# A change to a kernel

A Trainium2 kernel in raw Bass. Each change is traced through the code before it is run; then its result is given, and at the end why.

## The inputs

From the reference program:

~~~python
D_MODEL = 1024
BATCH = 1
SEQ = 2048
DEPTH = 2
CHUNK = 64
Q_BLOCK = 128
ROPE_THETA = 10000.0
EPS = 1e-6
DIFF_HEADS = 4
DIFF_HEAD_DIM = 64
DIFF_V_DIM = 2 * DIFF_HEAD_DIM
DIFF_QK = DIFF_HEADS * 2 * DIFF_HEAD_DIM
DIFF_WIDTH = DIFF_HEADS * DIFF_V_DIM
POOL_WINDOWS = (2, 4, 8, 16)
POOL_GROUPS = len(POOL_WINDOWS)
POOL_WIDTH = D_MODEL // 2
POOL_GROUP_DIM = POOL_WIDTH // POOL_GROUPS
AB_WIDTH = DIFF_WIDTH + POOL_WIDTH
AB_IN = 2 * DIFF_QK + DIFF_WIDTH + POOL_WIDTH + AB_WIDTH
SWA_HEADS = 16
SWA_KV_HEADS = 2
SWA_GROUP = SWA_HEADS // SWA_KV_HEADS
SWA_HEAD_DIM = 64
SWA_WIDTH = SWA_HEADS * SWA_HEAD_DIM
SWA_KV = SWA_KV_HEADS * SWA_HEAD_DIM
SWA_WINDOW = 128
WINDOW_CHUNKS = SWA_WINDOW // CHUNK
C_IN = SWA_WIDTH + 2 * SWA_KV + SWA_WIDTH
N_EVEN = (DEPTH + 1) // 2
N_ODD = DEPTH // 2
kernel_name = "hybrid_diffattn_pool_swa_sandwich"
_drawn_inputs = setup_inputs
def setup_inputs(seed: int = 0) -> dict:
    key = jax.random.key(seed)
    ks = jax.random.split(key, 12)
    f32 = jnp.float32
    nrm = lambda k, shape, s: jax.random.normal(k, shape, f32) * s
    return {
        "x": nrm(ks[0], (BATCH, SEQ, D_MODEL), 1.0),
        "norm_pre": 1.0 + nrm(ks[1], (DEPTH, D_MODEL), 0.05),
        "norm_post": 1.0 + nrm(ks[2], (DEPTH, D_MODEL), 0.05),
        "ab_w_in": nrm(ks[3], (N_EVEN, D_MODEL, AB_IN), D_MODEL ** -0.5),
        "ab_w_out": nrm(ks[4], (N_EVEN, AB_WIDTH, D_MODEL), AB_WIDTH ** -0.5),
        "diff_lambda": nrm(ks[5], (N_EVEN, 4, DIFF_HEAD_DIM), 0.1),
        "diff_subln": 1.0 + nrm(ks[6], (N_EVEN, DIFF_V_DIM), 0.05),
        "pool_w": nrm(ks[7], (N_EVEN, POOL_GROUPS, POOL_GROUP_DIM, POOL_GROUP_DIM), POOL_GROUP_DIM ** -0.5),
        "pool_scale": 1.0 + nrm(ks[8], (N_EVEN, POOL_WIDTH), 0.1),
        "c_w_in": nrm(ks[9], (N_ODD, D_MODEL, C_IN), D_MODEL ** -0.5),
        "c_w_out": nrm(ks[10], (N_ODD, SWA_WIDTH, D_MODEL), SWA_WIDTH ** -0.5),
        "c_sinks": nrm(ks[11], (N_ODD, SWA_HEADS), 0.5),
    }
def setup_inputs(seed=0):
    import zlib
    import numpy as np
    out = dict(_drawn_inputs(seed))
    spreads = {}
    factors = {'c_sinks': 8.0}
    for name, (base, spread) in spreads.items():
        noise = np.random.default_rng([zlib.crc32(name.encode()), seed]).standard_normal(out[name].shape)
        drawn = base * np.exp(spread * noise) if base else spread * noise
        out[name] = __import__('jax').numpy.asarray(drawn.astype(out[name].dtype))
    for name, factor in factors.items():
        out[name] = (out[name] * factor).astype(out[name].dtype)
    return out
~~~

## The kernel

This version passes the check below. Parts that the changes do not touch are left out, as marked.

~~~python
from contextlib import ExitStack
import numpy as np
import concourse.bass as bass
from concourse import mybir
F32 = mybir.dt.float32
F32R = mybir.dt.float32r
ALU = mybir.AluOpType
ACT = mybir.ActivationFunctionType
AX = mybir.AxisListType
P = 128
SEQ = 2048
DM = 1024
KT = DM // P
TT = SEQ // P
SB = 512
NSB = SEQ // SB
EPS = 1e-6
ROPE_THETA = 10000.0
HEADS0 = 4
HD = 64
QK0, V0, U0 = 512, 512, 512
G0 = {"q": 0, "k": 4, "v": 8, "u": 12, "gate": 16}
G1 = {"q": 0, "k": 8, "v": 9, "gate": 10}
NG0, NG1 = 24, 18
WINDOWS = (2, 4, 8, 16)
LAMBDA_INIT = 0.2
PARTS0 = [(1, "query", "query"), (1, "query", "query"), (2, "rope", "rope"), (4, "plain", "plain"), (4, "silu", "silu")]
PARTS1 = [(4, "query", "query"), (1, "rope", "plain"), (4, "silu", "silu")]
def rope_tables():
    inv = (ROPE_THETA ** (-np.arange(0, HD, 2) / HD)).astype(np.float32)
    ang = np.arange(SEQ, dtype=np.float32)[None, :] * inv[:, None]
    cos, sin = np.cos(ang), np.sin(ang)
    return (np.ascontiguousarray(np.concatenate([cos, cos, cos, cos])),
            np.ascontiguousarray(np.concatenate([sin, -sin, sin, -sin])))
def pool_edge():
    t = np.zeros((P, len(WINDOWS), 16), np.float32)
    for g, w in enumerate(WINDOWS):
        t[:, g, :] = (np.float32(1.0) / np.minimum(np.arange(1, 17), w).astype(np.float32))[None, :]
    return t
class Core:
    def __init__(self):
        self.spent = []
    def semaphore(self, nc, ctx, name):
        made = ctx.enter_context(nc.semaphore(name))
        self.spent.append(made)
        return made
    def clear_spent(self, nc):
# ... lines 48 to 55 stand in the diff
def phase_constants(nc, c, a):
    with ExitStack() as ctx:
        lam_in = ctx.enter_context(nc.sbuf_tensor("lam_in", [P, 4, HD], F32))
        lam_prod = ctx.enter_context(nc.sbuf_tensor("lam_prod", [P, 2, HD], F32))
        lam_sum = ctx.enter_context(nc.sbuf_tensor("lam_sum", [P, 2], F32))
        lam_exp = ctx.enter_context(nc.sbuf_tensor("lam_exp", [P, 2], F32))
        subln_in = ctx.enter_context(nc.sbuf_tensor("subln_in", [P, 1], F32))
        loaded = c.semaphore(nc, ctx, ("const_loaded"))
        zeroed = c.semaphore(nc, ctx, ("const_zeroed"))
        step = c.semaphore(nc, ctx, ("const_step"))
        exped = c.semaphore(nc, ctx, ("const_exped"))
        block = ctx.enter_context(nc.Block())
        @block.sync
        def _(sp):
            sp.dma_start(lam_in[:], a["diff_lambda"].rearrange("a n d -> a (n d)").to_broadcast([P, 4 * HD])
                         ).then_inc(loaded, 16)
            sp.dma_start(subln_in[:], a["diff_subln"].rearrange("a p -> p a")).then_inc(loaded, 16)
            sp.dma_start(c.pool_scale[:], a["pool_scale"].rearrange("a (g p) -> p (a g)", p=P),
                         allow_slow_non_contiguous=True).then_inc(loaded, 16)
            sp.dma_start(c.sinks[:], a["c_sinks"].to_broadcast([P, 16])).then_inc(loaded, 16)
            sp.wait_ge(loaded, 64)
        @block.gpsimd
        def _(pool):
            pool.memset(c.ident[:], 0.0).then_inc(zeroed, 1)
            pool.memset(c.ones[:], 1.0)
            pool.memset(c.eps[:], EPS)
            pool.memset(c.mask_q[:].bitcast(F32), 0.0).then_inc(zeroed, 1)
            pool.memset(c.mask_k[:].bitcast(F32), 0.0).then_inc(zeroed, 1)
            pool.memset(c.mask_all[:].bitcast(F32), 0.0).then_inc(zeroed, 1)
            pool.wait_ge(zeroed, 4)
            pool.memset(c.mask_q[0:1, 0:HD].bitcast(F32), 1.0)
            pool.memset(c.mask_all[0:1, :].bitcast(F32), 1.0)
            pool.memset(c.mask_k[0:1, :].bitcast(F32), -2.0 ** 120)
            pool.affine_select(out=c.ident[:], in_=c.ident[:], compare_op=ALU.not_equal, fill=1.0, base=0,
                               pattern=[[-1, P]], channel_multiplier=1).then_inc(zeroed, 1)
        @block.vector
        def _(dve):
            dve.memset(c.lower[0:HD, :], 0.0)
            dve.memset(c.lower[HD:P, :], 1.0)
            dve.wait_ge(loaded, 64)
            dve.tensor_tensor(lam_prod[:], lam_in[:, 0:4:2], lam_in[:, 1:4:2], ALU.mult).then_inc(step, 1)
            dve.wait_ge(step, 1)
            dve.reduce_sum(lam_sum[:], lam_prod[:], AX.X).then_inc(step, 1)
            dve.tensor_scalar(c.subln[:], subln_in[:], 1.0 - LAMBDA_INIT, None, ALU.mult)
            dve.memset(c.lam[:, 0:1], 1.0)
            dve.wait_ge(exped, 1)
            dve.scalar_tensor_tensor(c.lam[:, 1:2], lam_exp[:, 1:2], LAMBDA_INIT, lam_exp[:, 0:1],
                                     ALU.subtract, ALU.subtract).then_inc(step, 1)
            dve.wait_ge(step, 3)
        @block.scalar
        def _(act):
            act.wait_ge(step, 2)
            act.activation(lam_exp[:], lam_sum[:], ACT.Exp).then_inc(exped, 1)
def in_projection(nc, name, c, w, hn_hi, hn_lo, parts, out, load=None, norm=None):
    NX = 4
    SIDE = SB // P
    groups = sum(2 * n for n, _, _ in parts)
    w_groups = w.rearrange("(k p) n -> p k n", p=P)
    with ExitStack() as ctx:
        def sb(nm, shape, dt=F32):
            return ctx.enter_context(nc.sbuf_tensor(f"{name}_{nm}", shape, dt))
        def sem(nm):
            return c.semaphore(nc, ctx, (f"{name}_{nm}"))
        cos, sin = sb("cos", [P, SEQ]), sb("sin", [P, SEQ])
        w_raw = [sb(f"w_raw{b}", [P, KT, P]) for b in range(2)]
# ... lines 121 to 132 left out
            scaled, turned, tile_hi, tile_lo = sem("scaled"), sem("turned"), sem("tile_hi"), sem("tile_lo")
            def side_bank(t, h):
                return c.bank[4 + 2 * (t % 2) + h][:]
            def hn_cols(t, h):
                return slice(None), slice(4 * h, 4 * h + 4), slice(t * P, (t + 1) * P)
        def halves(s):
            return [slice(at, at + SB // 2) for at in (s * SB, s * SB + SB // 2)]
        tables = sem("tables_loaded")
        hn_loaded = [sem(f"hn_loaded{s}") for s in range(NSB)]
        hn_hi_ready = [sem(f"hn_hi_ready{s}") for s in range(NSB)]
        hn_split = [sem(f"hn_split{s}") for s in range(NSB)]
        w_loaded = [sem(f"w_loaded{b}") for b in range(2)]
        hi_ready = [sem(f"w_hi_ready{b}") for b in range(2)]
        lo_ready = [sem(f"w_lo_ready{b}") for b in range(2)]
        product = [sem(f"product{b}") for b in range(2)]
        bank_free = [sem(f"bank_free{b}") for b in range(2)]
        roped = sem("roped")
        stored = [sem(f"stored{s}") for s in range(NSB)]
        block = ctx.enter_context(nc.Block())
        def walk(eng, step, first=0):
            done, ropes = 0, 0
            for at, (pairs, even, odd) in enumerate(parts):
                looped = pairs - 1 if at == len(parts) - 1 else pairs
                turned = [kind in ("query", "rope") for kind in (even, odd)]
                per = sum(turned)
                def pair(i, last):
                    for b, kind in enumerate((even, odd)):
                        m = done // 2 + i
                        r = ropes + per * i + (b if turned[0] else 0)
                        step(2 * m + b, m, b, r, kind, last)
                if looped == 1:
                    pair(0, False)
                else:
                    with eng.Fori(0, looped) as i:
                        pair(i, False)
                if looped < pairs:
                    pair(looped, True)
                done += 2 * pairs
                ropes += per * pairs
        @block.sync
        def _(sp):
            for s in range(NSB):
                sp.sem_inc(stored[s], 16)
            def load_w(n, b):
                sp.dma_start(w_raw[b][:], w_groups[:, :, bass.ds(n * P, P)]).then_inc(w_loaded[b], 16)
            def load_x(t):
                sp.dma_start(x[t % NX][:], x_tiles[t]).then_inc(x_loaded[t % NX], 16)
            if norm:
                load_x(0)
                sp.dma_start(gain[:], bcast_row(norm[1], DM)).then_inc(gain_loaded, 16)
# ... lines 183 to 190 stand in the diff
                    for half in range(SB // SD):
                        tok = slice(s * SB + half * SD, s * SB + (half + 1) * SD)
# ... lines 193 to 198 stand in the diff
                load_x(t)
                if t == NX:
                    sp.dma_start(cos[:], c.rope_cos).then_inc(tables, 16)
                    sp.dma_start(sin[:], c.rope_sin).then_inc(tables, 16)
            if not norm:
                sp.dma_start(cos[:], c.rope_cos).then_inc(tables, 16)
                sp.dma_start(sin[:], c.rope_sin).then_inc(tables, 16)
            def step(n, m, b, r, kind, last):
                if not last:
                    sp.wait_ge(lo_ready[b], m + 1)
                    load_w(n + 2, b)
                for s in range(NSB):
                    if kind in ("query", "rope"):
                        sp.wait_ge(roped, 4 * r + s + 3)
                    else:
                        sp.wait_ge(bank_free[b], 4 * m + s + 5)
                    sp.dma_start(out[n, :, s * SB:(s + 1) * SB], stage[s][:]).then_inc(stored[s], 16)
            walk(sp, step)
            for s in range(NSB):
                sp.wait_ge(stored[s], 16 * (groups + 1))
        @block.scalar
        def _(act):
            for b in range(2):
                act.sem_inc(bank_free[b], NSB)
            def split(m, b):
                act.wait_ge(w_loaded[b], 16 * (m + 1))
                act.activation(w_hi[b][:], w_raw[b][:], ACT.Copy).then_inc(hi_ready[b], 1)
            def square(t):
                act.wait_ge(x_loaded[t % NX], 16 * (t // NX + 1))
                act.activation(hn_lo[:, :, (TT - 1) * P:], x[t % NX][:].rearrange("p (k n) -> p k n", n=P),
                               ACT.Square, accum_out=ss[:, t:t + 1]).then_inc(stat, 1)
            def logarithm(t):
                act.wait_ge(stat, 2 * t + 1)
                act.activation(ln[:, t:t + 1], ss[:, t:t + 1], ACT.Ln, bias=c.eps[:], scale=1.0 / DM).then_inc(stat, 1)
            def reciprocal_root(t):
                act.wait_ge(stat, 2 * t + 2)
                act.activation(rstd[:, t:t + 1], ln[:, t:t + 1], ACT.Exp, scale=-0.5).then_inc(rstd_ready, 1)
            def side_hi(t, h):
                if h == 0:
                    act.wait_ge(turned, t + 1)
                hi = act.activation(hn_hi[hn_cols(t, h)], side_bank(t, h).rearrange("p (k n) -> p k n", k=4), ACT.Copy)
                if h == 1:
                    hi.then_inc(tile_hi, 1)
            if norm:
                act.preload_act_table_set("natural_log_exp_and_others")
                for t in range(-2, TT):
                    if t + 2 < TT:
                        square(t + 2)
                    if t >= 0:
                        side_hi(t, 0)
                    if t + 2 < TT:
                        logarithm(t + 2)
                    if t >= 0:
                        side_hi(t, 1)
                    if t + 2 < TT:
# ... lines 254 to 261 stand in the diff
                    act.wait_ge(hn_loaded[s], 16 * SB // SD)
                    for tok in halves(s):
# ... lines 264 to 269 stand in the diff
                    if kind not in ("query", "rope"):
                        act.wait_ge(product[b], 4 * m + s + 1)
                        act.wait_ge(stored[s], 16 * (n + 1))
                        act.activation(stage[s][:], c.bank[4 * b + s][:],
                                       ACT.Silu if kind == "silu" else ACT.Copy).then_inc(bank_free[b], 1)
                if not last:
                    act.wait_ge(product[b], 4 * m + 4)
                    split(m + 1, b)
            walk(act, step)
        @block.gpsimd
        def _(pool):
            pool.sem_inc(roped, 2)
            def split(m, b):
                pool.wait_ge(hi_ready[b], m + 1)
                pool.tensor_tensor(w_lo[b][:], w_raw[b][:], w_hi[b][:].bitcast(F32), ALU.subtract
                                   ).then_inc(lo_ready[b], 1)
            split(0, 0)
            split(0, 1)
            def step(n, m, b, r, kind, last):
                if kind in ("query", "rope"):
                    for s in range(NSB):
                        pool.wait_ge(bank_free[b], 4 * m + s + 5)
                        pool.wait_ge(stored[s], 16 * (n + 1))
                        pool.tensor_tensor(stage[s][:], direct[s % 2][:], rotated[s % 2][:], ALU.add
                                           ).then_inc(roped, 1)
                if not last:
                    split(m + 1, b)
            walk(pool, step)
        @block.vector
        def _(dve):
            if load is not None:
                for s in range(NSB):
                    for n, tok in enumerate(halves(s)):
                        dve.wait_ge(hn_hi_ready[s], n + 1)
                        dve.tensor_tensor(hn_lo[:, :, tok], hn_lo[:, :, tok].bitcast(F32), hn_hi[:, :, tok].bitcast(F32),
                                          ALU.subtract).then_inc(hn_split[s], 1)
            def scale(t):
                dve.wait_ge(rstd_ready, t + 1)
                dve.scalar_tensor_tensor(x[t % NX][:], x[t % NX][:], rstd[:, t:t + 1], gain[:], ALU.mult, ALU.mult
                                         ).then_inc(scaled, 1)
            def side_lo(t):
                dve.wait_ge(tile_hi, t + 1)
                for h in range(2):
                    lo = dve.tensor_tensor(hn_lo[hn_cols(t, h)], side_bank(t, h).rearrange("p (k n) -> p k n", k=4),
                                           hn_hi[hn_cols(t, h)].bitcast(F32), ALU.subtract)
                lo.then_inc(tile_lo, 1)
            if norm:
                dve.wait_ge(gain_loaded, 16)
                scale(0)
                scale(1)
# ... lines 320 to 348 left out
        @block.tensor
        def _(pe):
            def turn(t):
                pe.wait_ge(scaled, t + 1)
                if t >= 2:
                    pe.wait_ge(tile_lo, t - 1)
                for k in range(KT):
                    tr = pe.transpose(side_bank(t, k // 4)[:, (k % 4) * P:(k % 4 + 1) * P],
                                      x[t % NX][:, k * P:(k + 1) * P], c.ident[:])
                tr.then_inc(turned, 1)
            if norm:
                for t in range(SIDE + 2):
                    turn(t)
            def step(n, m, b, r, kind, last):
                first = norm is not None and isinstance(n, int) and n == 0
                pe.wait_ge(lo_ready[b], m + 1)
                for s in range(NSB):
                    if first:
                        pe.wait_ge(tile_lo, SIDE * (s + 1))
                    if load is not None:
                        pe.wait_ge(hn_split[s], 2)
                    pe.wait_ge(bank_free[b], 4 * m + s + 1)
                    tok = slice(s * SB, (s + 1) * SB)
                    for k in range(KT):
                        bank = c.bank[4 * b + s][:]
                        pe.matmul(bank, w_hi[b][:, k], hn_hi[:, k, tok], start=(k == 0), stop=False)
                        pe.matmul(bank, w_hi[b][:, k], hn_lo[:, k, tok], start=False, stop=False)
                        mm = pe.matmul(bank, w_lo[b][:, k], hn_hi[:, k, tok], start=False, stop=(k == KT - 1))
                    mm.then_inc(product[b], 1)
                    if first:
                        for t in range(SIDE * (s + 1) + 2, min(SIDE * (s + 2) + 2, TT)):
                            turn(t)
            walk(pe, step)
def differential_attention(nc, c, proj, o_out):
# ... lines 383 to 404 left out
    with ExitStack() as ctx:
        def sb(name, shape, dt=F32):
            return ctx.enter_context(nc.sbuf_tensor("da_" + name, shape, dt))
        def sem(name):
            return c.semaphore(nc, ctx, ("da_" + name))
# ... lines 410 to 452 left out
        block = ctx.enter_context(nc.Block())
# ... lines 454 to 458 left out
        @block.sync
        def _(sp):
# ... lines 461 to 492 left out
        @block.gpsimd
        def _(pool):
            with pool.Fori(0, 2) as i:
                def split(g):
                    h, j, r = g // 8, g % 8, g % 2
                    tok = slice(j * 2 * P, (j + 1) * 2 * P)
                    pool.wait_ge(split_hi, STEPS * i + g + 1)
                    pool.tensor_tensor(q_lo[r][:], raw_q[r][:], q_hi[r][:].bitcast(F32), ALU.subtract)
                    pool.tensor_tensor(k_stack[h][:, :, tok], raw_k[r][:], k_take[r][:], ALU.subtract
                                       ).then_inc(split_lo, 1)
                split(0)
                for u in range(UNITS + 1):
                    if u % 2 == 0 and u // 2 + 1 < STEPS:
                        split(u // 2 + 1)
                    if u >= 1:
                        v = u - 1
                        pool.wait_ge(weighted, UNITS * i + v + 1)
                        pool.sem_inc(pool_passed, 1)
                        for n, (at, keys) in enumerate(chunks(v)):
                            first, other = probs[v % 3][:, 0, at:at + keys], probs[v % 3][:, 1, at:at + keys]
                            scaled = pool.tensor_scalar(other, other, weight[v % 2][:, 1, n:n + 1], 1.0, ALU.mult, ALU.mult)
                            if (v, n) in by_vector:
                                scaled.then_inc(second, 1)
                            else:
                                pool.tensor_scalar(first, first, weight[v % 2][:, 0, n:n + 1], 1.0, ALU.mult, ALU.mult
                                                   ).then_inc(both_scaled, 1)
                                k = by_pool.index((v, n))
                                pool.wait_ge(both_scaled, len(by_pool) * i + k + 1)
                                pool.tensor_tensor(first, first, other, ALU.add).then_inc(pool_joined, 1)
        @block.scalar
        def _(act):
            act.preload_act_table_set("natural_log_exp_and_others")
            with act.Fori(0, 2) as i:
                def split(g):
                    h, j, r = g // 8, g % 8, g % 2
                    tok = slice(j * 2 * P, (j + 1) * 2 * P)
                    act.wait_ge(raw_loaded[r], LOADS * (STEPS // 2) * i + LOADS * (g // 2 + 1))
                    if g >= 2:
                        act.wait_ge(scores, 2 * CHUNKS * i + 2 * chunk_base[2 * g - 2])
                    act.activation(q_hi[r][:], raw_q[r][:], ACT.Copy)
                    act.activation(k_take[r][:].bitcast(F32R), raw_k[r][:], ACT.Copy, scale=c.lower[:]).then_inc(split_hi, 1)
# ... lines 534 to 568 left out
                split(0)
                values_hi(0)
                for u in range(UNITS + 2):
                    if u % 2 == 0 and u // 2 + 1 < STEPS:
                        split(u // 2 + 1)
# ... lines 574 to 586 left out
        @block.vector
        def _(dve):
# ... lines 589 to 676 left out
        @block.tensor
        def _(pe):
# ... lines 679 to 726 left out
                    for k in range(part * tiles // parts, (part + 1) * tiles // parts):
                        q = slice(P if k == tiles - 1 else 0, 2 * P)
                        out = o_bank[r][:, q]
                        pe.matmul(out, v_hi[h][:, k], wt_hi[r][:, k, q], start=(k == 0), stop=False)
                        pe.matmul(out, v_hi[h][:, k], wt_lo[r][:, k, q], start=False, stop=False)
                        mm = pe.matmul(out, v_lo[h][:, k], wt_hi[r][:, k, q], start=False, stop=(k == tiles - 1))
                    if part == parts - 1:
                        mm.then_inc(output, 1)
                turn_values(0)
                score(0, 0)
                for u in range(UNITS + 2):
                    for n in range(4):
                        if u >= 2 and n < len(chunks(u - 2)):
                            turn_weights(u - 2, n)
                        if (u, n) in every and (u, n) != every[-1]:
                            score(*every[every.index((u, n)) + 1])
                        if u >= 4:
                            values((u - 4) // 2, 4 * (u % 2) + n, 8)
                    if u % 2 == 1 and u // 2 + 1 < STEPS:
                        turn_values(u // 2 + 1)
                values(STEPS - 1, 0, 1)
def pooling(nc, c, proj, w, edge, b_out, w_next, w_next_hi, w_next_lo):
    RAWS = 4
    AT_ONCE = KT // len(WINDOWS)
    PAD = 16
    NGR = len(WINDOWS)
    with ExitStack() as ctx:
        def sb(name, shape, dt=F32):
            return ctx.enter_context(nc.sbuf_tensor("pl_" + name, shape, dt))
        def sem(name):
            return c.semaphore(nc, ctx, ("pl_" + name))
        u = [sb(f"u{r}", [P, PAD + SEQ]) for r in range(2)]
        run = [sb(f"run{r}", [P, PAD + SEQ]) for r in range(2)]
        diff = [sb(f"diff{r}", [P, SEQ]) for r in range(2)]
        d_hi = [sb(f"d_hi{r}", [P, SEQ], F32R) for r in range(2)]
        d_lo = [sb(f"d_lo{r}", [P, SEQ], F32R) for r in range(2)]
        w_raw, w_hi, w_lo = sb("w_raw", [P, NGR, P]), sb("w_hi", [P, NGR, P], F32R), sb("w_lo", [P, NGR, P], F32R)
        edges = sb("edges", [P, NGR, 16])
        next_raw = [sb(f"next_raw{r}", [P, DM]) for r in range(RAWS)]
        stage = [sb(f"stage{r}", [P, SB]) for r in range(4)]
        cleared, consts = sem("cleared"), sem("consts")
        u_loaded = [sem(f"u_loaded{r}") for r in range(2)]
        chained, differed = sem("chained"), sem("differed")
        hi_ready, lo_ready = sem("hi_ready"), sem("lo_ready")
        last_lo_ready = sem("last_lo_ready")
        w_hi_ready, w_lo_ready = sem("w_hi_ready"), sem("w_lo_ready")
        product, staged = sem("product"), sem("staged")
        stored = [sem(f"stored{r}") for r in range(4)]
        next_loaded = [sem(f"next_loaded{r}") for r in range(RAWS)]
        next_hi_ready, next_lo_ready = sem("next_hi_ready"), sem("next_lo_ready")
# ... lines 777 to 784 stand in the diff
                sp.dma_start(next_raw[k % RAWS][:], w_next[k * P:(k + 1) * P]).then_inc(next_loaded[k % RAWS], 16)
            for g in range(NGR):
# ... lines 787 to 792 stand in the diff
                for s in range(NSB):
                    sp.wait_ge(staged, NSB * g + s + 1)
                    sp.dma_start(b_out[g, :, s * SB:(s + 1) * SB], stage[s][:]).then_inc(stored[s], 16)
            for s in range(NSB):
                sp.wait_ge(stored[s], 16 * NGR)
        @block.gpsimd
        def _(pool):
            for r in range(2):
                pool.memset(u[r][:, 0:PAD], 0.0)
                pool.memset(run[r][:, 0:PAD], 0.0).then_inc(cleared, 1)
            pool.wait_ge(w_hi_ready, 1)
            pool.tensor_tensor(w_lo[:], w_raw[:], w_hi[:].bitcast(F32), ALU.subtract).then_inc(w_lo_ready, 1)
            for g in range(NGR):
                for k in range(g * AT_ONCE, (g + 1) * AT_ONCE):
                    pool.wait_ge(next_hi_ready, k + 1)
                    pool.tensor_tensor(w_next_lo[:, k], next_raw[k % RAWS][:], w_next_hi[:, k].bitcast(F32), ALU.subtract
                                       ).then_inc(next_lo_ready, 1)
                if g < NGR - 1:
                    pool.wait_ge(hi_ready, g + 1)
                    pool.tensor_tensor(d_lo[g % 2][:], diff[g % 2][:], d_hi[g % 2][:].bitcast(F32), ALU.subtract
                                       ).then_inc(lo_ready, 1)
        @block.vector
        def _(dve):
            steps = 0
            def chain(ins):
                nonlocal steps
                steps += 1
# ... lines 820 to 826 stand in the diff
                src, span = token, 1
                for r in range(win.bit_length() - 1):
                    dst = run[r % 2]
                    chain(dve.tensor_tensor(dst[:, PAD:], src[:, PAD:], src[:, PAD - span:PAD + SEQ - span], ALU.add))
                    src, span = dst, 2 * span
                if g >= 2:
# ... lines 833 to 838 stand in the diff
            r = (NGR - 1) % 2
            for s in range(NSB):
                tok = slice(s * SB, (s + 1) * SB)
                dve.wait_ge(hi_ready, NGR + s)
                dve.tensor_tensor(d_lo[r][:, tok], diff[r][:, tok], d_hi[r][:, tok].bitcast(F32), ALU.subtract
                                  ).then_inc(last_lo_ready, 1)
        @block.scalar
        def _(act):
            act.wait_ge(consts, 32)
            act.activation(w_hi[:], w_raw[:], ACT.Copy).then_inc(w_hi_ready, 1)
            def take(g):
                for s in range(NSB):
                    act.wait_ge(product, NSB * g + s + 1)
                    if g >= 1:
                        act.wait_ge(stored[s], 16 * g)
                    act.activation(stage[s][:], c.bank[4 * (g % 2) + s][:], ACT.Copy, scale=c.pool_scale[:, g:g + 1]
                                   ).then_inc(staged, 1)
            for g in range(NGR):
                for k in range(g * AT_ONCE, (g + 1) * AT_ONCE):
                    act.wait_ge(next_loaded[k % RAWS], 16 * (k // RAWS + 1))
                    act.activation(w_next_hi[:, k], next_raw[k % RAWS][:], ACT.Copy).then_inc(next_hi_ready, 1)
                act.wait_ge(differed, g + 1)
                if g >= 2:
                    act.wait_ge(product, NSB * (g - 1))
                for tok in [slice(0, SEQ)] if g < NGR - 1 else [slice(s * SB, (s + 1) * SB) for s in range(NSB)]:
                    act.activation(d_hi[g % 2][:, tok], diff[g % 2][:, tok], ACT.Copy).then_inc(hi_ready, 1)
                if g >= 1:
                    take(g - 1)
            take(NGR - 1)
        @block.tensor
        def _(pe):
            pe.wait_ge(w_lo_ready, 1)
            for g in range(NGR):
                if g < NGR - 1:
                    pe.wait_ge(lo_ready, g + 1)
                for s in range(NSB):
                    if g == NGR - 1:
                        pe.wait_ge(last_lo_ready, s + 1)
                    if g >= 2:
                        pe.wait_ge(staged, NSB * (g - 2) + s + 1)
                    bank, tok = c.bank[4 * (g % 2) + s][:], slice(s * SB, (s + 1) * SB)
                    pe.matmul(bank, w_hi[:, g], d_hi[g % 2][:, tok], start=True, stop=False)
                    pe.matmul(bank, w_hi[:, g], d_lo[g % 2][:, tok], start=False, stop=False)
                    pe.matmul(bank, w_lo[:, g], d_hi[g % 2][:, tok], start=False, stop=True).then_inc(product, 1)
SD = 256
NSD = SEQ // SD
def output_projection(nc, c, name, w, y_in, x_in, gain_post, h_out, heads=None, gain_pre=None, hn_out=None, weights=None):
    w_rows = None if weights else w.rearrange("(k p) n -> k p n", p=P)
    x_tiles = x_in.rearrange("(t p) d -> t p d", p=P)
    h_tiles = h_out.rearrange("(t p) d -> t p d", p=P)
    HALF = KT // 2
    with ExitStack() as ctx:
        def sb(nm, shape, dt=F32):
            return ctx.enter_context(nc.sbuf_tensor(f"{name}_{nm}", shape, dt))
        def sem(nm):
            return c.semaphore(nc, ctx, (f"{name}_{nm}"))
        if weights:
            w_hi, w_lo = weights
        else:
            w_hi, w_lo = sb("w_hi", [P, KT, DM], F32R), sb("w_lo", [P, KT, DM], F32R)
            w_raw = sb("w_raw", [P, KT, DM])
# ... lines 900 to 937 left out
        block = ctx.enter_context(nc.Block())
# ... lines 939 to 960 left out
        @block.sync
        def _(sp):
# ... lines 963 to 977 left out
            if not weights:
                for k in range(KT):
                    sp.dma_start(w_raw[:, k], w_rows[k]).then_inc(w_loaded[k], 16)
# ... lines 981 to 1015 left out
        @block.gpsimd
        def _(pool):
# ... lines 1018 to 1036 left out
            for k in range(0, 0 if weights else KT, 2):
                pool.wait_ge(w_hi_ready, k + 1)
                pool.tensor_tensor(w_lo[:, k], w_raw[:, k], w_hi[:, k].bitcast(F32), ALU.subtract
# ... lines 1040 to 1049 left out
        @block.scalar
        def _(act):
# ... lines 1052 to 1102 left out
            for k in range(0 if weights else KT):
                act.wait_ge(w_loaded[k], 16)
                act.activation(w_hi[:, k], w_raw[:, k], ACT.Copy).then_inc(w_hi_ready, 1)
# ... lines 1106 to 1125 left out
        @block.vector
        def _(dve):
# ... lines 1128 to 1153 left out
            for k in range(1, 0 if weights else KT, 2):
                dve.wait_ge(w_hi_ready, k + 1)
                dve.tensor_tensor(w_lo[:, k], w_raw[:, k], w_hi[:, k].bitcast(F32), ALU.subtract
# ... lines 1157 to 1171 left out
        @block.tensor
        def _(pe):
# ... lines 1174 to 1218 left out
def sliding_window_attention(nc, c, proj, y_out):
# ... lines 1220 to 1229 left out
    with ExitStack() as ctx:
        def sb(name, shape, dt=F32):
            return ctx.enter_context(nc.sbuf_tensor("sw_" + name, shape, dt))
        def sem(name):
            return c.semaphore(nc, ctx, ("sw_" + name))
# ... lines 1235 to 1267 left out
        block = ctx.enter_context(nc.Block())
# ... lines 1269 to 1290 left out
        @block.sync
        def _(sp):
# ... lines 1293 to 1331 left out
        @block.gpsimd
        def _(pool):
            pool.memset(raw_k[0][:, :, 0:HD], 0.0).then_inc(cleared, 1)
            pool.memset(raw_v[0][:, 0:HD], 0.0).then_inc(cleared, 1)
            def split_q(B, p, piece):
                heads = slice(PH * piece, PH * piece + PH)
                pool.wait_ge(q_hi_ready, PIECES * B + piece + 1)
                pool.tensor_tensor(by_head(q_lo[p], heads), chunked(raw_q[p], heads),
                                   by_head(q_hi[p], heads).bitcast(F32), ALU.subtract
                                   ).then_inc(q_lo_ready, 1)
            def split_k(B, p):
                pool.wait_ge(k_hi_ready, B + 1)
                pool.tensor_tensor(k_stack[p][:], raw_k[p][:], k_take[:], ALU.subtract).then_inc(k_ready, 1)
            def normalize(b, r):
                pool.wait_ge(inverted, b + 1)
                pool.tensor_tensor(probs[r][:], probs[r][:], inverse[r][:].unsqueeze(2).to_broadcast([P, UN, P]),
                                   ALU.mult).then_inc(weighted, 1)
            split_k(0, 0)
            for piece in range(PIECES):
                split_q(0, 0, piece)
            def slot(i, p, j, b, lacks):
                if not lacks(back=1):
                    normalize(b - 1, (j - 1) % 4)
                if not lacks(ahead=1):
                    split_q(2 * i + p + 1, 1 - p, j)
                    if j == K_SLOT:
                        split_k(2 * i + p + 1, 1 - p)
            passes(pool, slot, lambda: normalize(BATCHES - 1, 3))
        @block.scalar
        def _(act):
# ... lines 1362 to 1405 left out
        @block.vector
        def _(dve):
# ... lines 1408 to 1474 left out
        @block.tensor
        def _(pe):
# ... lines 1477 to 1537 left out
def build(nc, a, out):
# ... lines 1539 to 1547 left out
    with ExitStack() as ctx:
        def sb(name, shape, dt=F32):
            return ctx.enter_context(nc.sbuf_tensor(name, shape, dt))
# ... lines 1551 to 1562 left out
        with ExitStack() as layer:
            w_hi = layer.enter_context(nc.sbuf_tensor("w_out0_hi", [P, KT, DM], F32R))
            w_lo = layer.enter_context(nc.sbuf_tensor("w_out0_lo", [P, KT, DM], F32R))
# ... lines 1566 to 1592 left out
~~~

## The check

Each version is built for the chip and then run in the instruction-level simulator with its race detector on. The run must end, and the outputs must be finite and agree with the reference within bounds. A version can fail by a data race, a semaphore race, a deadlock, NaN or inf, wrong values, a read of memory that it has not written, or a refusal by the build. The simulator fills memory that was never written with NaN and refuses most reads of bytes that still belong to an earlier tile. The race detector takes semaphore waits and drains, with what follows from them, as order. Queue order serves between TensorE's matmuls and transposes, except in the row-tile case below; on another engine it does not order a compute instruction's write after an earlier compute instruction's read, whatever the distance. It also counts as data races, when nothing orders them, two engines on one PSUM bank and 32-partition quadrant, reads included; two matmuls from different row tiles of one tiling mode into one bank and quadrant; and two Pool instructions in which different Q7 cores both read or both write the same 16 partitions, the cores being counted from each operand's start partition. A wait on an engine's compute instruction covers its earlier compute instructions. Most reads of SBUF or PSUM bytes last written under another tensor's name are refused, padding included.

## Change 1, to the kernel above

~~~diff
--- before.py
+++ after.py
@@ -48,8 +48,16 @@
         with nc.Block() as block:
             @block.gpsimd
             def _(pool):
-                for made in self.spent:
+                for made in self.spent[0::3]:
                     pool.sem_clear(made)
+            @block.vector
+            def _(dve):
+                for made in self.spent[1::3]:
+                    dve.sem_clear(made)
+            @block.scalar
+            def _(act):
+                for made in self.spent[2::3]:
+                    act.sem_clear(made)
         self.spent = []
 def bcast_row(vec, n):
     return vec.rearrange("(a n) -> a n", a=1).to_broadcast([P, n])
@@ -183,8 +191,8 @@
                 load_x(1)
                 for t in range(2, NX):
                     load_x(t)
-            load_w(0, 0)
             if load is None:
+                load_w(0, 0)
                 load_w(1, 1)
             else:
                 for s in range(NSB):
@@ -193,6 +201,7 @@
                         sp.dma_start(hn_lo[:, :, tok].bitcast(F32), load[s * SB // SD + half]
                                      ).then_inc(hn_loaded[s], 16)
                     if s == 0:
+                        load_w(0, 0)
                         load_w(1, 1)
             for t in range(NX, TT if norm else 0):
                 sp.wait_ge(turned, t - NX + 1)
@@ -254,8 +263,6 @@
                         reciprocal_root(t + 2)
                     if t in (0, 1):
                         split(0, t)
-            else:
-                split(0, 0)
             act.preload_act_table_set("silu_and_others")
             if load is not None:
                 for s in range(NSB):
@@ -264,6 +271,7 @@
                         act.activation(hn_hi[:, :, tok], hn_lo[:, :, tok].bitcast(F32), ACT.Copy
                                        ).then_inc(hn_hi_ready[s], 1)
                     if s == 0:
+                        split(0, 0)
                         split(0, 1)
             def step(n, m, b, r, kind, last):
                 for s in range(NSB):
@@ -777,8 +785,6 @@
         block = ctx.enter_context(nc.Block())
         @block.sync
         def _(sp):
-            sp.dma_start(w_raw[:], w.rearrange("g c d -> c g d")).then_inc(consts, 16)
-            sp.dma_start(edges[:], edge).then_inc(consts, 16)
             def load_next(k):
                 if k >= RAWS:
                     sp.wait_ge(next_lo_ready, k - RAWS + 1)
@@ -787,6 +793,9 @@
                 if g >= 2:
                     sp.wait_ge(differed, g - 1)
                 sp.dma_start(u[g % 2][:, PAD:], proj[G0["u"] + g]).then_inc(u_loaded[g % 2], 16)
+                if g == 0:
+                    sp.dma_start(w_raw[:], w.rearrange("g c d -> c g d")).then_inc(consts, 16)
+                    sp.dma_start(edges[:], edge).then_inc(consts, 16)
                 for k in range(g * AT_ONCE, (g + 1) * AT_ONCE):
                     load_next(k)
             for g in range(NGR):
@@ -820,7 +829,6 @@
                 ins.then_inc(chained, 1)
                 dve.wait_ge(chained, steps)
             dve.wait_ge(cleared, 2)
-            dve.wait_ge(consts, 32)
             for g, win in enumerate(WINDOWS):
                 token = u[g % 2]
                 dve.wait_ge(u_loaded[g % 2], 16 * (g // 2 + 1))
@@ -833,6 +841,8 @@
                     dve.wait_ge(lo_ready, g - 1)
                 chain(dve.scalar_tensor_tensor(diff[g % 2][:], src[:, PAD:], 1.0 / win, token[:, PAD:],
                                                ALU.mult, ALU.subtract))
+                if g == 0:
+                    dve.wait_ge(consts, 32)
                 chain(dve.tensor_tensor(diff[g % 2][:, 0:16], src[:, PAD:PAD + 16], edges[:, g, :], ALU.mult))
                 dve.tensor_tensor(diff[g % 2][:, 0:16], diff[g % 2][:, 0:16], token[:, PAD:PAD + 16], ALU.subtract
                                   ).then_inc(differed, 1)
~~~

### Trace

1. The hunks in order.
 - `clear_spent`: the `sem_clear` of every semaphore in `self.spent`, all by Pool before, is dealt out as `[0::3]` to Pool, `[1::3]` to VectorE, `[2::3]` to ScalarE, inside one `nc.Block()`.
 - in_projection sync: `load_w(0, 0)` moves inside `if load is None`. In the `load` branch it goes after the two `hn_lo` loads of s=0. Buffer `w_raw[0]`, semaphore `w_loaded[0]`.
 - in_projection scalar: `else: split(0, 0)` goes away. `split(0, 0)` now stands before `split(0, 1)` after s=0. `w_hi[0]`, `hi_ready[0]`.
 - pooling sync: the loads of `w_raw` and `edges` (`consts`) move behind the first `u` load.
 - pooling vector: `dve.wait_ge(consts, 32)` moves from the front to g=0, just before the `edges` read.

2. Coverage of the clear. For a list of length n, residues 0, 1 and 2 modulo 3 cover each index once. With n=4 (`loaded`, `zeroed`, `step`, `exped`), Pool takes 0 and 3, VectorE 1, ScalarE 2. `self.spent = []` still stands after the `with`, so all three bodies see the full list. No entry is skipped or taken twice by position.

3. Can a clear meet an unfinished increment or wait? Take `zeroed`: Pool increments it five times and waits only for 4. The fifth, on `affine_select(...).then_inc(zeroed, 1)`, has no waiter. Pool cleared it before, and now VectorE does. If nothing, the end of a Block included, ordered Pool's last instruction before the clear, this would be a race. The printed code shows what that end orders: `c.ident` is written by that same `affine_select`, and `turn` in the next phase reads it on TensorE with only `pe.wait_ge(scaled, t + 1)` and `tile_lo`. No semaphore from Pool's write reaches that read, so the version that passes depends on the Block end ordering Pool's completion before other engines. The same end orders the fifth increment before VectorE's clear.

4. A second case of that kind: `next_lo_ready` in pooling reaches 8, while sync waits at most for `k - RAWS + 1` = 4. Increments 5 to 8 come from Pool and may now be cleared elsewhere. The same Block end covers them. Waits are no worse: before, Pool cleared semaphores such as `product`, waited on by ScalarE, so waits on foreign engines already had to be past.

5. Can a clear land after the next phase's use? In in_projection sync starts with `sp.sem_inc(stored[s], 16)`. Previously Pool's clear had to precede that through the clear block's end. VectorE's and ScalarE's clears sit before the same end, each in its own engine's stream. The three bodies touch disjoint entries, so they need no order among themselves. Two entries could be one physical semaphore only if a semaphore were reused before a clear. Then the reused phase would start from a non-zero count, for example `loaded` at 64, and its first waits would pass early. The call sites in `build` are left out, but the slicing does not create such a reuse. Whether `sem_clear` is accepted on these two engines: the Trainium skill does not name the call. Its PSUM page calls semaphore operations sequencer instructions, and each engine has its own sequencer.

6. in_projection with `norm` and `load is None`: sync issues `load_w(0, 0)` and then `load_w(1, 1)`, as before. ScalarE does `split(0, t)` at t=0 and t=1. Each `hi_ready[b]` reaches 1 once. Pool's `split(0, 0)` waits `hi_ready[0] >= 1`. Nothing changes in this path.

7. in_projection with `load`: sync queues halves 0 and 1 of s=0, each incrementing `hn_loaded[0]` by 16, then w0 and w1, then s=1..3. Nothing in the printed load loop waits on a split. ScalarE waits `hn_loaded[0] >= 16 * 512 / 256 = 32`, copies two halves with `hn_hi_ready[0]` going to 2, then `split(0, 0)` waits `w_loaded[0] >= 16`. That is exactly the one queued load, incrementing its own semaphore, so no other DMA can fill the count. `w_hi[0]` is written and `hi_ready[0]` becomes 1, then b=1 likewise.

8. Is there a cycle in that path? VectorE's first wait is `hn_hi_ready[0] >= 1`, which is met before the splits. Pool waits `hi_ready[0]`, then increments `lo_ready[0]`. TensorE waits `lo_ready[0] >= 1` and `hn_split[0] >= 2`. ScalarE needs neither TensorE nor Pool before finishing s=3. No cycle. In the walk, m=0 waits `lo_ready[0] >= 1` before `load_w(2, 0)`, then `w_loaded[0]` reaches 32 for `split(1, 0)`. The last pair has `last` true and loads nothing. Counts are unchanged.

9. Would a call with neither `norm` nor `load` lose its split? Such a call would lack `split(0, 0)`, but it already lacked any `split(0, 1)` in the printed text, so Pool's `hi_ready[1]` wait would never have ended. No such call can exist in the passing version. The table set is no concern either: the split's `Copy` now runs after `preload_act_table_set("silu_and_others")`, and the Trainium skill's ScalarE page says copy appears in every set.

10. Pooling, sync order: u0, then `w_raw`, `edges`, next 0 and 1. At g=1: u1, next 2 and 3. The first waits come at g=2: `differed >= 1`, and `next_lo_ready >= 1` for k=4. The constant loads are issued before all of them, so ScalarE's `consts >= 32` is reachable. Both DMAs share `consts`, but 32 is the full total of the two, so a partial count cannot satisfy it.

11. Pooling, VectorE: at g=0 it waits `cleared >= 2` and `u_loaded[0] >= 16`. One chained add writes `run[0]` (window 2, one round) and `diff[0]` follows. These read only `u`, `run` and their 16 padding columns, set by Pool before `cleared`. Then `consts >= 32` stands before the `edges[:, 0, :]` read. Groups 1 to 3 come later on the same engine. `w_raw` is read by ScalarE after its own wait, and by Pool after `w_hi_ready`, which follows it.

12. Did the removed early wait protect anything else? The `chained` counter is incremented and waited by VectorE alone: g=0 gives 1, 2, 3, with the consts wait between 2 and 3. `differed >= 1` for sync needs `consts`, whose loads are already queued at g=0. No cycle. At the phase end VectorE has passed `consts`, so its clear is ordered too.

13. Weighing: no fault follows from the DMA moves, since every moved read keeps a full-count wait. The riskiest new access is the clear by VectorE or ScalarE of a semaphore with unwaited Pool increments (`zeroed`, `next_lo_ready`). It is closed by the Block end that also has to order Pool's `affine_select` on `c.ident` before TensorE's transposes. The forecast is a pass, with a small remainder for the unseen call sites of `clear_spent`.

Verdict before the run: it passes the check (chance of passing: 88 in 100).

### Result

The version passed the check.

## Why change 1 passed

A near version deadlocked:

~~~text
DeadlockException: Deadlock detected!
simulate(): machine quiescent with 29 timeline(s) still parked — deadlock:
  core 0 I-9058: parked on SemWait { wait: SyncWait { sync_type: semaphore, id: 172, ant_name: Some("pl_differed"), wait_mode: sem_ge_imm, wait_value: Some(1), wait_reg: None }, receive_overhead_ns: 0 }
  core 0 I-9112: parked on SemWait { wait: SyncWait { sync_type: semaphore, id: 176, ant_name: Some("pl_w_hi_ready"), wait_mode: sem_ge_imm, wait_value: Some(1), wait_reg: None }, receive_overhead_ns: 35 }
[cut]
~~~

From that version to this one:

~~~diff
--- before.py
+++ after.py
@@ -794,4 +794,7 @@
                     sp.wait_ge(differed, g - 1)
                 sp.dma_start(u[g % 2][:, PAD:], proj[G0["u"] + g]).then_inc(u_loaded[g % 2], 16)
+                if g == 0:
+                    sp.dma_start(w_raw[:], w.rearrange("g c d -> c g d")).then_inc(consts, 16)
+                    sp.dma_start(edges[:], edge).then_inc(consts, 16)
                 for k in range(g * AT_ONCE, (g + 1) * AT_ONCE):
                     load_next(k)
@@ -827,5 +830,4 @@
                 dve.wait_ge(chained, steps)
             dve.wait_ge(cleared, 2)
-            dve.wait_ge(consts, 32)
             for g, win in enumerate(WINDOWS):
                 token = u[g % 2]
@@ -840,4 +842,6 @@
                 chain(dve.scalar_tensor_tensor(diff[g % 2][:], src[:, PAD:], 1.0 / win, token[:, PAD:],
                                                ALU.mult, ALU.subtract))
+                if g == 0:
+                    dve.wait_ge(consts, 32)
                 chain(dve.tensor_tensor(diff[g % 2][:, 0:16], src[:, PAD:PAD + 16], edges[:, g, :], ALU.mult))
                 dve.tensor_tensor(diff[g % 2][:, 0:16], diff[g % 2][:, 0:16], token[:, PAD:PAD + 16], ALU.subtract
~~~

The place most easily broken is `consts`. The change removes both leading `consts` loads from pooling's sync stream and must queue them again before sync can block.

The rule comes from the code: a `wait_ge` needs its increments queued where no wait that depends on it stands in front. `if g == 0:` queues `w_raw` and `edges` right after the first `u` load. Sync's first waits come at g=2, `differed` ≥ 1 and then `next_lo_ready` ≥ 1 for k=4. The two loads give 2 × 16 = 32, so both `consts` waits pass only on the full total. VectorE's moved wait stands directly before the first `edges` read, and ScalarE waits before it reads `w_raw`.

The near version lacks those two loads, so nothing increments `consts`. VectorE stops at its leading `dve.wait_ge(consts, 32)` and `differed` stays 0: sync's wait for `pl_differed` ≥ 1 is I-9058. ScalarE stops before writing `w_hi`, so `pl_w_hi_ready` ≥ 1 is never met: I-9112, likely Pool's wait before `w_lo`. The message names no engine, and the lines about `consts` itself may be in the cut part.

The split clears are kept safe by the waits on each phase's DMAs and by the Block ends, which order the compute engines' last increments before them. The `load_w(0, 0)` move keeps one load for one `split(0, 0)`.

The trace in hindsight. The forecast was right. Steps 10 to 12 decided it: both `consts` loads are queued before sync's first wait, 32 is their full total, and VectorE waits before reading `edges`. Recounting: `zeroed` gets 5 increments, `next_lo_ready` 8 against a highest wait of 4, `chained` 3 in g=0, and `w_loaded[0]` 32 for `split(1, 0)`. Step 5 rested on call sites left out and on `sem_clear` being accepted on VectorE and ScalarE; the pass settles that for the build and simulator, while a chip run was not run. Steps 3 and 4 inferred the Block end's ordering from `c.ident`; the detector's silence agrees.

To carry over. When DMA loads are moved later in an issuing engine's stream, check that they are still issued, that their increments sum to every waited count, and that no wait ahead of them depends on their data; when the consumer's wait moves too, check that it still precedes the first read.
